# A change to a kernel

A Trainium2 kernel in raw Bass. Each change is traced through the code before it is run; then its result is given, and at the end why.

## The inputs

From the reference program:

~~~python
D_MODEL = 1024
BATCH = 1
SEQ = 1024
DEPTH = 1
DEC_BATCH = 8
DEC_SEQ = 4
PAST_LEN = 4096
PAGE_SIZE = 128
D_MIX = D_MODEL
HG_WIDTH = D_MIX // 2
HG_HEADS = 4
HG_DK = HG_WIDTH // HG_HEADS
HG_DV = HG_DK
HG_CHUNK = 64
NSA_WIDTH = D_MIX - HG_WIDTH
NSA_HEADS = 8
NSA_DK = NSA_WIDTH // NSA_HEADS
NSA_KV_HEADS = 2
NSA_GROUP = NSA_HEADS // NSA_KV_HEADS
CMP_STRIDE = 16
CMP_BLOCK = 32
CMP_PARTS = CMP_BLOCK // CMP_STRIDE
CMP_HIDDEN = 4 * NSA_DK
SLC_BLOCK = 64
SLC_TOPK = 16
WINDOW = 512
WIN_QBLOCK = 128
SLC_QBLOCK = 16
N_KV_SLOTS = 4
D_FF = 2816
CONV_W = 3
EPS = 1e-6
COL_KV = N_KV_SLOTS * NSA_KV_HEADS * NSA_DK
COL_WIN = 2 * NSA_KV_HEADS * NSA_DK
COL_GATE = 3 * NSA_HEADS
SPLITS = (HG_WIDTH, HG_WIDTH, HG_WIDTH, HG_WIDTH, NSA_WIDTH, COL_KV, COL_WIN, COL_GATE)
D_IN = 4 * HG_WIDTH + NSA_WIDTH + COL_KV + COL_WIN + COL_GATE
kernel_name = "hgrn2_nsa_convffn_hybrid_step"
_drawn_inputs = setup_inputs
def setup_inputs(seed: int = 0) -> dict:
    key = jax.random.key(seed)
    ks = jax.random.split(key, 24)
    f32 = jnp.float32
    nrm = lambda k, shape, scale=1.0: scale * jax.random.normal(k, shape, f32)
    n_pages = PAST_LEN // PAGE_SIZE
    n_used = DEC_BATCH * n_pages
    n_pool = n_used + n_used // 4
    win_len = min(WINDOW, PAST_LEN)
    page_table = jax.random.permutation(ks[3], n_pool)[:n_used].reshape(DEC_BATCH, n_pages).astype(jnp.int32)
    return {
        "x_prompt": nrm(ks[0], (BATCH, SEQ, D_MODEL)),
        "x_sample": nrm(ks[1], (DEC_BATCH, DEC_SEQ, D_MODEL)),
        "cache_nsa_kv": nrm(ks[2], (DEPTH, n_pool, PAGE_SIZE, N_KV_SLOTS, NSA_KV_HEADS, NSA_DK)),
        "cache_win_kv": nrm(ks[4], (DEPTH, DEC_BATCH, win_len, 2, NSA_KV_HEADS, NSA_DK)),
        "state_hgrn": nrm(ks[5], (DEPTH, DEC_BATCH, HG_HEADS, HG_DK, HG_DV), 0.3),
        "state_ffn_conv": nrm(ks[6], (DEPTH, DEC_BATCH, CONV_W - 1, D_FF)),
        "page_table": page_table,
        "norm1": 1.0 + nrm(ks[7], (DEPTH, D_MODEL), 0.05),
        "w_in": nrm(ks[8], (DEPTH, D_MODEL, D_IN), D_MODEL ** -0.5),
        "hg_lb_logits": nrm(ks[9], (DEPTH + 1, HG_WIDTH)),
        "hg_norm": 1.0 + nrm(ks[10], (DEPTH, HG_WIDTH), 0.05),
        "cmp_pe": nrm(ks[11], (DEPTH, 2, CMP_PARTS, CMP_STRIDE, NSA_DK), 0.5),
        "cmp_w1": nrm(ks[12], (DEPTH, 2, CMP_PARTS, CMP_STRIDE, NSA_DK, CMP_HIDDEN), (CMP_BLOCK * NSA_DK) ** -0.5),
        "cmp_w2": nrm(ks[13], (DEPTH, 2, CMP_HIDDEN, NSA_DK), CMP_HIDDEN ** -0.5),
        "w_out": nrm(ks[14], (DEPTH, D_MIX, D_MODEL), D_MIX ** -0.5),
        "norm2": 1.0 + nrm(ks[15], (DEPTH, D_MODEL), 0.05),
        "w_gate": nrm(ks[16], (DEPTH, D_MODEL, D_FF), D_MODEL ** -0.5),
        "w_val": nrm(ks[17], (DEPTH, D_MODEL, D_FF), D_MODEL ** -0.5),
        "conv_w": nrm(ks[18], (DEPTH, CONV_W, D_FF), CONV_W ** -0.5),
        "conv_b": nrm(ks[19], (DEPTH, D_FF), 0.02),
        "w_down": nrm(ks[20], (DEPTH, D_FF, D_MODEL), D_FF ** -0.5),
        "norm_f": 1.0 + nrm(ks[21], (D_MODEL,), 0.05),
    }
def setup_inputs(seed=0):
    import zlib
    import numpy as np
    out = dict(_drawn_inputs(seed))
    spreads = {}
    factors = {'conv_b': 5.743}
    for name, (base, spread) in spreads.items():
        noise = np.random.default_rng([zlib.crc32(name.encode()), seed]).standard_normal(out[name].shape)
        drawn = base * np.exp(spread * noise) if base else spread * noise
        out[name] = jnp.asarray(drawn.astype(out[name].dtype))
    for name, factor in factors.items():
        out[name] = (out[name] * factor).astype(out[name].dtype)
    return out
~~~

## The kernel

This version passes the check below. Parts that the changes do not touch are left out, as marked.

~~~python
from contextlib import ExitStack
import concourse.bass as bass
from concourse import mybir
F32 = mybir.dt.float32
F32R = mybir.dt.float32r
I32 = mybir.dt.int32
U32 = mybir.dt.uint32
ALU = mybir.AluOpType
ACT = mybir.ActivationFunctionType
AX = mybir.AxisListType
P = 128
D = 1024
KD = D // P
# ... lines 14 to 16 left out
TOK = T + DT
NT = T // P + 1
HGW = 512
HH = 4
NH, NG, DK = 8, 2, 64
# ... lines 22 to 27 left out
QW = D // 4
# ... lines 29 to 32 left out
NCP = T // 16
# ... lines 34 to 36 left out
    def __init__(self, eng, sem, base=0):
        self.eng, self.sem, self.base, self.n = eng, sem, base, 0
# ... lines 39 to 71 left out
def project_in(nc, io, keep, scratch, consts_sb):
    qh, fg, qn = keep["qh"], keep["fg"], keep["qn"]
# ... lines 74 to 79 left out
    LW = D_IN - 6 * HGW
# ... lines 81 to 90 left out
    with ExitStack() as ctx:
        sb = lambda name, shape: ctx.enter_context(nc.sbuf_tensor(name, shape, F32))
        sem = lambda name: ctx.enter_context(nc.semaphore(name))
        xin = sb("xin", [P, 3, D])
        xn = sb("xn", [P, 2, D])
# ... lines 96 to 98 left out
        g1 = sb("g1", [P, KD])
        two = lambda name, shape: ctx.enter_context(nc.sbuf_tensor(name, shape, F32R))
        xH, xL = two("xH", [P, KD, TOK]), two("xL", [P, KD, TOK])
        raw = sb("raw1", [P, KD, LW])
        wH, wL = two("wH1", [P, 2, KD, LW]), two("wL1", [P, 2, KD, LW])
        stage = sb("stage", [P, 4, LW])
        sq = stage[:].rearrange("p s n -> p (s n)")[:, 0:D]
# ... lines 106 to 114 left out
        w_in_s = consts_sb["soft"]["p1_w_in0"]
        xH_ready, wH_ready, wL_ready = sem("p1_xH_ready"), sem("p1_wH_ready"), sem("p1_wL_ready")
# ... lines 117 to 119 left out
        cached = consts_sb["soft"]["p1_cached"]
        def rows(t):
            return P if t < NT - 1 else DT
        def evacuate(eng, u, kind, g, a, n0, nw, copy):
            eng.wait_ge(unit_ready, u + 1)
            b = bank[u % 8]
            if kind == "fm" and g < 4:
                copy((qh, fg)[g // 2][:, 2 * (g % 2) + a, n0:n0 + nw], b[:, 0:nw]).then_inc(kept[u % 2], 1)
            elif kind == "fm":
                a += 2 * (g % 2)
                copy(qn[:, 2 * a, n0:n0 + nw], b[0:64, 0:nw])
                copy(qn[:, 2 * a + 1, n0:n0 + nw], b[64:128, 0:nw]).then_inc(kept[u % 2], 1)
            else:
# ... lines 133 to 136 left out
                copy(stage[0:r, j % 4, 0:nw], b[0:r, 0:nw]).then_inc(kept[u % 2], 1)
        def high_part(j):
# ... lines 139 to 142 left out
            nc.scalar.copy(wH[:, j % 2, :, 0:w], raw[:, :, 0:w]).then_inc(wH_ready, 1)
        def rest(j):
            w = GROUPS[j][1]
            nc.vector.wait_ge(wH_ready, j + 1)
            nc.vector.tensor_tensor(wL[:, j % 2, :, 0:w], raw[:, :, 0:w], wH[:, j % 2, :, 0:w].bitcast(F32), ALU.subtract
                                    ).then_inc(wL_ready, 1)
# ... lines 149 to 169 left out
        def _(pool):
            for j, (c, w) in enumerate(GROUPS):
                if j >= 1:
                    pool.wait_ge(wL_ready, j)
                pool.dma_start(raw[:, :, 0:w], io["w_in"][0].rearrange("(k p) n -> p k n", p=P)[:, :, c:c + w]).then_inc(w_in_s, 16)
# ... lines 175 to 177 left out
        def _(act):
# ... lines 179 to 189 left out
            for u, (kind, g, a, n0, nw) in enumerate(units):
                if u in group_start and group_of(u) + 1 < len(GROUPS):
                    high_part(group_of(u) + 1)
                if u % 2 == 1:
                    evacuate(act, u, kind, g, a, n0, nw, lambda o, i: nc.scalar.copy(o, i))
        @block.vector
        def _(dve):
            nc.vector.memset(ss[:], 1.0).then_inc(ss_ready, 1)
            dve.wait_ge(g1_in, 16)
            for t in range(NT):
                r = rows(t)
                dve.wait_ge(ss_ready, t + 2)
                nc.vector.tensor_scalar(rstd[0:r, t:t + 1], ss[0:r, t:t + 1], 1.0 / D, EPS, ALU.mult, ALU.add).then_inc(rstd_ready, 1)
# ... lines 203 to 208 left out
                for h in range(2):
# ... lines 210 to 215 left out
                    for k in range(4):
                        last = nc.vector.scalar_tensor_tensor(xL[:, 4 * h + k, t * P:t * P + r], src[:, k, 0:r],
                                                              g1[:, 4 * h + k:4 * h + k + 1],
                                                              xH[:, 4 * h + k, t * P:t * P + r].bitcast(F32), ALU.mult, ALU.subtract)
# ... lines 220 to 222 left out
            for u, (kind, g, a, n0, nw) in enumerate(units):
# ... lines 224 to 228 left out
        def _(pe):
# ... lines 230 to 242 left out
            for u, (kind, g, a, n0, nw) in enumerate(units):
                j = group_of(u)
                if u == group_start[j]:
                    pe.wait_ge(wL_ready, j + 1)
                if u >= 8:
                    pe.wait_ge(kept[u % 2], (u - 8) // 2 + 1)
                for k in range(KD):
                    for part, (wp, xp) in enumerate(((wH, xH), (wL, xH), (wH, xL))):
                        flags = {"start": k + part == 0, "stop": k == KD - 1 and part == 2}
                        if kind == "fm":
                            last = nc.tensor.matmul(bank[u % 8][:, 0:nw], wp[:, j % 2, k, a * P:(a + 1) * P], xp[:, k, n0:n0 + nw], **flags)
                        else:
                            r = rows(a)
                            last = nc.tensor.matmul(bank[u % 8][0:r, 0:nw], xp[:, k, a * P:a * P + r], wp[:, j % 2, k, 0:nw], **flags)
                last.then_inc(unit_ready, 1)
HALVES = (64, 32, 16, 8, 4, 2, 1)
def hgrn(nc, io, keep, scratch, consts_sb):
    qh, fg = keep["qh"], keep["fg"]
# ... lines 261 to 263 left out
    with ExitStack() as ctx:
        sb = lambda name, shape: ctx.enter_context(nc.sbuf_tensor(name, shape, F32))
        sem = lambda name: ctx.enter_context(nc.semaphore("p2_" + name))
# ... lines 267 to 316 left out
        def _(sp):
# ... lines 318 to 325 left out
            sp.dma_start(scratch["q_T"], keep["qn"][:]).then_inc(qT_out, 16)
# ... lines 327 to 351 left out
        def _(pool):
            pool.wait_ge(qT_out, 16)
            pool.dma_start(keep["w1"][:].rearrange("p k q s h -> p (k q s) h"),
                           io["cmp_w1"][0].rearrange("k q (s u) d h -> (u d) (k q s) h", u=2)).then_inc(consts_sb["soft"]["p3_w1_in"], 16)
        @block.scalar
        def _(act):
# ... lines 358 to 368 left out
            with act.Fori(0, HH) as h:
# ... lines 370 to 372 left out
                nc.scalar.copy(A[:], row(fg)).then_inc(copied, 1)
                nc.scalar.copy(Q[:], row(qh)).then_inc(copied, 1)
                nc.scalar.copy(K[:], row(kk)).then_inc(copied, 1)
                nc.scalar.copy(vd[:], v_tok[0:DT, NC, bass.ds(h * P, P)]).then_inc(copied, 1)
# ... lines 377 to 380 left out
                for l, half in enumerate(HALVES):
# ... lines 382 to 384 left out
                for j in range(2):
                    act.wait_ge(keT_ready, 3 * h + j + 1)
                    nc.scalar.copy(KEt[:, 4 * j:4 * j + 4, :], pa[j][:]).then_inc(keT_kept, 1)
                act.wait_ge(keT_ready, 3 * h + 3)
                nc.scalar.copy(KEtd[:], pd[0:DT, 384:512]).then_inc(keT_kept, 1)
                for c in range(NC):
                    act.wait_ge(o_ready, NC * h + c + 1)
                    nc.scalar.copy(o_tok[:, c, bass.ds(h * P, P)], po[c % 2][:, 0:P]).then_inc(o_kept, 1)
                act.wait_ge(oTd_ready, h + 1)
                nc.scalar.copy(oTd[:], pd[:, 128:160]).then_inc(oTd_kept, 1)
                act.wait_ge(od_ready, h + 1)
                nc.scalar.copy(o_tok[0:DT, NC, bass.ds(h * P, P)], pd[0:DT, 256:384]).then_inc(o_kept, 1)
# ... lines 397 to 402 left out
        def _(dve):
# ... lines 404 to 406 left out
            step(nc.vector.tensor_tensor(lgt[:], lgt[:], lmax[:].unsqueeze(1).to_broadcast([P, 2, HH]), ALU.subtract))
# ... lines 408 to 423 left out
            with dve.Fori(0, HH) as h:
# ... lines 425 to 427 left out
                nc.vector.tensor_tensor(ch(KE), ch(A)[:, :, P - 1:P].to_broadcast([P, NC, P]), ch(A), ALU.subtract)
                nc.vector.tensor_tensor(dc(KE), dc(A)[:, :, DS - 1:DS].to_broadcast([P, DB, DS]), dc(A), ALU.subtract).then_inc(d_ready, 1)
                for l, half in enumerate(HALVES):
                    a, w = halves(A, half), halves(W[:, l, :], half)
                    mid = a[:, :, half - 1:half].to_broadcast([P, a.shape[1], half])
                    nc.vector.tensor_tensor(w[:, :, 0:half], mid, a[:, :, 0:half], ALU.subtract)
                    nc.vector.tensor_tensor(w[:, :, half:], a[:, :, half:], mid, ALU.subtract).then_inc(d_ready, 1)
# ... lines 435 to 439 left out
                for l, half in enumerate(HALVES):
# ... lines 441 to 541 left out
def sample_attention(nc, io, keep, scratch, consts_sb):
    ident = consts_sb["ident"]
    kcT_p, vc_p = keep["kcT_p"], keep["vc_p"]
# ... lines 545 to 547 left out
    with ExitStack() as ctx:
        sb = lambda name, shape, dt=F32: ctx.enter_context(nc.sbuf_tensor("a3_" + name, shape, dt))
        sem = lambda name: ctx.enter_context(nc.semaphore("p3_" + name))
        sb("w1_place", W1_SHAPE)
        w1 = keep["w1"]
# ... lines 553 to 600 left out
        part = sb("part", [P, 1])
# ... lines 602 to 606 left out
        (page_in, small_in, w_in1, xp_in, idx_ready, setup_step, setup_done, bias_ready, bias_kept, kn_ready, kn_kept,
         prompt_done, gates_ready) = (sem(n) for n in (
             "page_in", "small_in", "w_in", "xp_in", "idx_ready", "setup_step", "setup_done", "bias_ready", "bias_kept",
             "kn_ready", "kn_kept", "prompt_done", "gates_ready"))
        w_carry = sem("w_carry")
        x_in = [consts_sb["soft"][f"p3_x_in{i}"] for i in range(4)]
# ... lines 613 to 624 left out
        def move_pairs(who, kv, q, rows, copy):
            src = tb[who][:].rearrange("p (s u c) -> p s u c", s=2, u=2)
            for g in range(NG):
                for u in range(2):
                    last = copy(XT[kv][64 * u:64 * u + 64, 2 * q:2 * q + 2, g, 0:rows], src[64 * g:64 * g + 64, :, u, 0:rows])
            last.then_inc(kept[who], 1)
        def move_transposed(eng, who, b, e, copy):
            eng.wait_ge(tr_ready, 24 * b + e + 9)
            if 4 <= e < 8 or 12 <= e < 16:
                if e % 4 >= 2:
                    eng.wait_ge(s_done, 8 * b + 4 * (e // 8) + e % 4 - 1)
                copy(KsT[who][:].rearrange("p s c -> p (s c)"), tb[who][:]).then_inc(kept[who], 1)
            else:
                move_pairs(who, (e // 8 if e < 16 else (e - 16) // 4), e % 4, P, copy)
# ... lines 639 to 649 left out
        def _(sp):
# ... lines 651 to 653 left out
            sp.dma_start(part[:], io["c_part"]).then_inc(page_in, 16)
# ... lines 655 to 686 left out
        def _(act):
# ... lines 688 to 690 left out
            nc.scalar.copy(bias[:], st[0][:, 0:4]).then_inc(bias_kept, 1)
            for e in range(1, 8, 2):
                act.wait_ge(tr_ready, e + 1)
                move_pairs(1, e // 4, e % 4, NCP, nc.scalar.copy)
# ... lines 695 to 703 left out
            nc.scalar.copy(vc_p[0:NCP - 1].rearrange("p g d -> p (g d)"), tb[1][0:NCP - 1, 0:P]).then_inc(c_vc, 1)
            act.wait_ge(w_done, 1)
            with act.Fori(0, DB // 2) as i:
                for j in range(2):
                    b = 2 * i + j
                    move = lambda *groups: [move_transposed(act, 1, b, e, nc.scalar.copy) for e in groups]
# ... lines 710 to 731 left out
                    nc.scalar.copy(vc[:, 0].rearrange("p g d -> p (g d)"), tb[1][:, 0:P])
                    nc.scalar.copy(vc[0:P - 1, 1].rearrange("p g d -> p (g d)"), tb[1][0:P - 1, P:2 * P]).then_inc(c_vc, 1)
        @block.vector
        def _(dve):
# ... lines 736 to 738 left out
            step(nc.vector.tensor_scalar(pagef[:], pagef[:], 8.0, part[:, 0:1], ALU.mult, ALU.add))
# ... lines 740 to 759 left out
            with dve.Fori(0, DB // 2) as i:
                for j in range(2):
# ... lines 762 to 843 left out
                    for k in range(2):
                        last = nc.vector.tensor_tensor(cc[:, k, :].rearrange("p (q r) -> p q r", r=R),
                                                       c0[:, k, :].unsqueeze(2).to_broadcast([P, 8, R]),
                                                       cb[1][:, 0:32].rearrange("p (q r) -> p q r", r=R), ALU.subtract)
# ... lines 848 to 864 left out
        def _(pe):
            pe.wait_ge(consts_sb["soft"]["p3_w1_in"], 16)
# ... lines 867 to 1066 left out
def prompt_attention(nc, io, keep, scratch, consts_sb):
    ident = consts_sb["ident"]
    kcT_p, vc_p = keep["kcT_p"], keep["vc_p"]
# ... lines 1070 to 1092 left out
    with ExitStack() as ctx:
        sb = lambda name, shape: ctx.enter_context(nc.sbuf_tensor("a4_" + name, shape, F32))
        sem = lambda name: ctx.enter_context(nc.semaphore("p4_" + name))
# ... lines 1096 to 1121 left out
        def move_group(eng, i, k, copy):
# ... lines 1123 to 1126 left out
            copy(PT[k % 2][0:rows, 0:n, :], pt[k % 2][0:rows, 0:n, :]).then_inc(kept[k % 2], 1)
        def move_keys(eng, e, copy):
            a, g, half = e // 4, e // 2 % 2, e % 2
            eng.wait_ge(kT_ready, e + 1)
            copy(KT[:, a, g, 512 * half:512 * half + 512], pt[e % 2][0:64].rearrange("p b c -> p (b c)")).then_inc(kT_kept[e % 2], 1)
        @block.sync
        def _(sp):
# ... lines 1134 to 1142 left out
            sp.dma_start(scratch["o_mix"][0:T, HGW:D].rearrange("(t p) n -> p t n", p=P), o[:]).then_inc(o_out, 16)
            sp.wait_ge(o_out, 16)
        @block.scalar
        def _(act):
# ... lines 1147 to 1153 left out
            with act.Fori(0, NH // 2) as i:
# ... lines 1155 to 1164 left out
                for it in items:
                    if it.n + 1 < NI:
                        probabilities(items[it.n + 1])
                    for k in it.groups:
                        if k % 2 == 1:
                            move_group(act, i, k, nc.scalar.copy)
        @block.vector
        def _(dve):
# ... lines 1173 to 1180 left out
            with dve.Fori(0, NH // 2) as i:
# ... lines 1182 to 1185 left out
                def maximum(it):
                    s = ps[it.n % 2]
                    dve.wait_ge(s_ready, NI * i + it.n + 1)
                    if it.kind == CMP:
# ... lines 1190 to 1194 left out
                        nc.vector.tensor_tensor(Pr[it.n % 2][:, 0:NQ * NBK].rearrange("p (t n) -> p t n", t=NQ), s3,
                                                nmc[:, it.j, :].unsqueeze(2).to_broadcast([P, NQ, NBK]), ALU.subtract).then_inc(max_ready, 1)
# ... lines 1197 to 1238 left out
                finish_kind(pending)
                assert cstep.n == n_cmp and kstep.n == n_kind and at["masked"] == n_masked
        @block.tensor
        def _(pe):
            pe.wait_ge(kv_in, 16)
            for e in range(8):
                a, g, half = e // 4, e // 2 % 2, e % 2
                if e >= 2:
                    pe.wait_ge(kT_kept[e % 2], e // 2)
                for b in range(4):
                    last = nc.tensor.transpose(pt[e % 2][0:64, b, :], kv[:, 4 * half + b, 256 * a + DK * g:256 * a + DK * g + DK], ident[:])
                last.then_inc(kT_ready, 1)
            pe.wait_ge(kT_kept[0], 4)
            pe.wait_ge(kT_kept[1], 4)
            pe.sem_inc(pv_ready, 2)
            with pe.Fori(0, NH // 2) as i:
                grp = i // 2
                def scores(it):
                    s = ps[it.n % 2]
                    pe.wait_ge(e_ready, NI * i + it.n + 1)
                    if it.qt == 0 and it.kind == SLC:
                        pe.wait_ge(q_in[it.j], 16 * i + 16)
                    pe.sem_inc(w_carry, 1)
                    if it.kind == CMP:
                        for t in range(NQ):
                            last = nc.tensor.matmul(s[:, NBK * t:NBK * t + NBK], q[:, it.j, t * P:t * P + P],
                                                    kcT_p[:, bass.ds(grp, 1), :].rearrange("p o n -> p (o n)"), start=True, stop=True)
                    else:
                        w = len(it.blocks) * P
                        for c in range(0, w, 512):
                            n = min(512, w - c)
                            keys = KT[:, it.kind - 1, bass.ds(grp, 1), it.k0 * P + c:it.k0 * P + c + n].rearrange("p o n -> p (o n)")
                            last = nc.tensor.matmul(s[:, c:c + n], q[:, it.j, it.qt * P:it.qt * P + P], keys, start=True, stop=True)
                    last.then_inc(s_ready, 1)
                def turn(k):
                    it, a, n = groups[k]
                    if a == 0:
                        pe.wait_ge(e_ready, NI * i + it.n + 3)
                    pe.wait_ge(kept[k % 2], NGR // 2 * i + k // 2 + 1)
                    if it.kind == CMP:
                        pe.sem_inc(w_carry, 1)
                    for b in range(n):
                        if it.kind == CMP:
                            last = nc.tensor.transpose(pt[k % 2][0:NBK, b, :], Pr[it.n % 2][:, NBK * (a + b):NBK * (a + b) + NBK], ident[:])
                        else:
                            last = nc.tensor.transpose(pt[k % 2][:, b, :], Pr[it.n % 2][:, P * (a + b):P * (a + b) + P], ident[:])
                    last.then_inc(t_ready, 1)
                def values(k):
                    it, a, n = groups[k]
                    if it.qt == 0 and a == 0:
                        pe.wait_ge(kind_done, NKD * i + it.c + 1)
                    pe.wait_ge(kept[k % 2], NGR // 2 * i + k // 2 + 2)
                    if it.kind == CMP:
                        pe.sem_inc(w_carry, 1)
                    for b in range(n):
                        if it.kind == CMP:
                            last = nc.tensor.matmul(pv[it.c % 2][:, a + b, :], PT[k % 2][0:NBK, b, :],
                                                    vc_p[:, bass.ds(grp, 1), :].rearrange("p o d -> p (o d)"), start=True, stop=True)
                        else:
                            last = nc.tensor.matmul(pv[it.c % 2][:, it.qt, :], PT[k % 2][:, b, :],
                                                    kv[:, it.blocks[a + b], bass.ds(grp * DK + (256 * (it.kind - 1) + P), DK)],
                                                    start=(a + b == 0), stop=(a + b == len(it.blocks) - 1))
                    last.then_inc(pv_ready, 1)
                scores(items[0])
                for it in items:
                    if it.n + 1 < NI:
                        scores(items[it.n + 1])
                    for k in it.groups:
                        turn(k)
                        if k > 0:
                            values(k - 1)
                values(NGR - 1)
def rows_of(t):
    return P if t < NT - 1 else DT
def project_out(nc, io, keep, scratch, consts_sb):
    ident, hH, hL = consts_sb["ident"], keep["hH"], keep["hL"]
# ... lines 1315 to 1333 stand in the diff
                             "xs_ready", "hT_ready", "hT_kept"))
        hH_ready = sem("hH_ready")
        block = ctx.enter_context(nc.Block())
        @block.sync
        def _(sp):
            sp.dma_start(g2[:], io["norm2"].rearrange("a (k p) -> p (a k)", p=P), allow_slow_non_contiguous=True).then_inc(g2_in, 16)
            for t in range(NT):
                r = rows_of(t)
                if t >= 3:
                    sp.wait_ge(x1_ready, 2 * (t - 2))
                sp.dma_start(o[0:r, t % 3, :], scratch["o_mix"][t * P:t * P + r, :]).then_inc(o_in[t % 3], 16)
                src = io["x_prompt"][0, t * P:(t + 1) * P, :] if t < NT - 1 else io["x_sample"].rearrange("b t d -> (b t) d")
# ... lines 1346 to 1352 stand in the diff
                pool.dma_start(scratch["x1"][t * P:t * P + r, :], x1[0:r, t % 2, :]).then_inc(x1_out[t % 2], 16)
            pool.wait_ge(x1_out[0], 16 * 5)
# ... lines 1355 to 1367 stand in the diff
                nc.scalar.activation(sq[0:r, :], x1[0:r, t % 2, :], ACT.Square, accum_out=ss[0:r, t:t + 1]).then_inc(ss_ready, 1)
                act.wait_ge(ms_ready, t + 1)
# ... lines 1370 to 1376 stand in the diff
                nc.vector.tensor_scalar(ss[0:r, t:t + 1], ss[0:r, t:t + 1], 1.0 / D, EPS, ALU.mult, ALU.add).then_inc(ms_ready, 1)
                dve.wait_ge(root_ready, t + 1)
                nc.vector.reciprocal(rt[0:r, t:t + 1], rt[0:r, t:t + 1]).then_inc(rstd_ready, 1)
                dve.wait_ge(rstd_ready, t + 1)
                if t >= 2:
                    dve.wait_ge(hT_ready, 2 * (t - 1))
                nc.vector.tensor_scalar(xs[0:r, t % 2, :], x1[0:r, t % 2, :], rt[0:r, t:t + 1], None, ALU.mult).then_inc(xs_ready, 1)
            def keep_hT(t):
                r = rows_of(t)
                for h in range(2):
                    dve.wait_ge(hT_ready, 2 * t + h + 1)
                    nc.vector.tensor_tensor(hH[:, 4 * h:4 * h + 4, t * P:t * P + r], th[h][:, :, 0:r],
                                            g2[:, 4 * h:4 * h + 4].unsqueeze(2).to_broadcast([P, 4, r]), ALU.mult).then_inc(hH_ready, 1)
                    dve.wait_ge(hH_ready, 2 * t + h + 1)
                    for k in range(4):
                        last = nc.vector.scalar_tensor_tensor(hL[:, 4 * h + k, t * P:t * P + r], th[h][:, k, 0:r],
# ... lines 1393 to 1400 stand in the diff
                        dve.wait_ge(x1_out[t % 2], 16 * (t // 2))
                        dve.wait_ge(xs_ready, t - 1)
                    dve.wait_ge(y_ready, 2 * t + h + 1)
                    nc.vector.tensor_tensor(x1[0:r, t % 2, 512 * h:512 * h + 512], py[2 * (t % 2) + h][0:r, :],
                                            x[0:r, t % 3, 512 * h:512 * h + 512], ALU.add).then_inc(x1_ready, 1)
                norm(t)
                if t >= 1:
                    keep_hT(t - 1)
            keep_hT(NT - 1)
        @block.tensor
        def _(pe):
            def turn_o(t):
                r = rows_of(t)
# ... lines 1414 to 1420 stand in the diff
            def turn_h(t):
                r = rows_of(t)
                pe.wait_ge(xs_ready, t + 1)
                for h in range(2):
                    if t >= 1:
                        pe.wait_ge(hT_kept, 2 * (t - 1) + h + 1)
                    for k in range(4):
# ... lines 1428 to 1445 stand in the diff
            turn_h(NT - 1)
def feed_forward(nc, io, keep, scratch, consts_sb):
    ident, y, wd, small_tail = consts_sb["ident"], keep["y"], keep["wd"], keep["tail_tok"]
    hH, hL = keep["hH"], keep["hL"]
    NF = FF // P
    UW = 2 + T + DB * (2 + DS)
    PARTS = [(0, 352), (352, 352), (704, 352)]
    with ExitStack() as ctx:
        sb = lambda name, shape: ctx.enter_context(nc.sbuf_tensor("a6_" + name, shape, F32))
        sem = lambda name: ctx.enter_context(nc.semaphore("p6_" + name))
        aT = sb("aT", [P, NF, TOK])
        raw, wH, wL = keep["raw"], keep["wH"], keep["wL"]
        U = [sb(f"U{i}", [P, UW]) for i in range(2)]
        C = sb("C", [P, TOK])
        flat = aT[:].rearrange("p f t -> p (f t)")
        small, past = flat[0:4, 0:FF], flat[0:2 * DB, FF:2 * FF]
        cw = sb("cw", [P, NF, 4])
        pastT = sb("pastT", [P, NF, 2 * DB])
        tails = sb("tails", [P, NF, 2 * DB + 2])
        cwj = sb("cwj", [P, 2, 4])
        ss, rt = sb("ss", [P, NT]), sb("rt", [P, NT])
        bank = [ctx.enter_context(nc.psum_tensor(f"f{i}", [P, 512], F32)) for i in range(8)]
        (small_in, cw_ready, cw_kept, past_kept, wd_free, u_ready, v_ready, u_kept, c_step, c_ready, g_ready, a_ready) = (
            sem(n) for n in ("small_in", "cw_ready", "cw_kept", "past_kept", "wd_free", "u_ready", "v_ready", "u_kept", "c_step",
                             "c_ready", "g_ready", "a_ready"))
        wH_ready, wL_ready, wd_half = sem("wH_ready"), sem("wL_ready"), sem("wd_half")
        wu_in = [sem("wu_in0"), sem("wu_in1")]
        wd_in = [consts_sb["soft"][f"p6_wd_in{i}"] for i in range(2)]
        (x1_in, nf_in, d_ready, y_ready, ss_ready, ms_ready, root_ready, out_step, out_ready, y_out, t_ready, t_kept, t_out) = (
            sem(n) for n in ("x1_in", "nf_in", "d_ready", "y_ready", "ss_ready", "ms_ready", "root_ready", "out_step", "out_ready",
                             "y_out", "t_ready", "t_kept", "t_out"))
        junk = U[0][:, 0:D]
        normf = U[1][:, 0:D]
        block = ctx.enter_context(nc.Block())
        prompt = lambda u, s: u[:, s:s + T]
        sample = lambda u, s: u[:, 2 + T:].rearrange("p (b t) -> p b t", b=DB)[:, :, s:s + DS]
        def finish(t):
            dve = nc.vector
            r = rows_of(t)
            dve.wait_ge(ss_ready, t + 1)
            nc.vector.tensor_scalar(ss[0:r, t:t + 1], ss[0:r, t:t + 1], 1.0 / D, EPS, ALU.mult, ALU.add).then_inc(ms_ready, 1)
            dve.wait_ge(root_ready, t + 1)
            nc.vector.reciprocal(rt[0:r, t:t + 1], rt[0:r, t:t + 1]).then_inc(out_step, 1)
            if t == 0:
                dve.wait_ge(nf_in, 16)
            dve.wait_ge(out_step, t + 1)
            nc.vector.scalar_tensor_tensor(y[0:r, t, :], y[0:r, t, :], rt[0:r, t:t + 1], normf[0:r], ALU.mult, ALU.mult).then_inc(out_ready, 1)
        @block.sync
        def _(sp):
            sp.dma_start(small[0:3, :], io["conv_w"][0]).then_inc(small_in, 16)
            sp.dma_start(small[3:4, :], io["conv_b"]).then_inc(small_in, 16)
            sp.dma_start(past, io["state_ffn_conv"][0].rearrange("b t f -> (b t) f")).then_inc(small_in, 16)
            wg = io["w_gate"][0].rearrange("(k p) n -> p k n", p=P)
            wv = io["w_val"][0].rearrange("(k p) n -> p k n", p=P)
            with sp.Fori(0, NF) as f:
                for a, w in enumerate((wg, wv)):
                    sp.wait_ge(wL_ready, 2 * f + a + 1)
                    sp.dma_start(raw[:, a], w[:, :, bass.ds(f * P, P)]).then_inc(wu_in[a], 16)
            sp.wait_ge(v_ready, NF + 2)
            for f0, f1 in ((0, NF // 4), (NF // 4, NF // 2)):
                sp.dma_start(wd[:, 0, f0:f1], io["w_down"][0].rearrange("(f p) n -> p f n", p=P)[:, f0:f1, 0:QW]).then_inc(wd_half, 16)
            sp.dma_start(y[:, 0:NT - 1, :], scratch["x1"][0:T].rearrange("(t p) n -> p t n", p=P)).then_inc(x1_in, 16)
            sp.dma_start(y[0:DT, NT - 1, :], scratch["x1"][T:TOK]).then_inc(x1_in, 16)
            sp.wait_ge(a_ready, NF + 1)
            sp.dma_start(normf, io["norm_f"].rearrange("(a n) -> a n", a=1).to_broadcast([P, D])).then_inc(nf_in, 16)
            sp.wait_ge(t_kept, 6)
            sp.dma_start(io["cv_p"][0, 0], small_tail[0:2, :]).then_inc(t_out, 16)
            sp.dma_start(io["cv_s"][0].rearrange("b t f -> (b t) f"), small_tail[2:18, :]).then_inc(t_out, 16)
            for t in range(NT):
                sp.wait_ge(out_ready, t + 1)
                dst = io["y_prompt"][0, t * P:(t + 1) * P, :] if t < NT - 1 else io["y_sample"].rearrange("b t d -> (b t) d")
                sp.dma_start(dst, y[0:rows_of(t), t, :]).then_inc(y_out, 16)
            sp.wait_ge(t_out, 32)
            sp.wait_ge(y_out, 16 * NT)
        @block.gpsimd
# ... lines 1521 to 1529 left out
        def _(act):
            act.wait_ge(cw_ready, 2)
            nc.scalar.copy(pastT[:].rearrange("p f t -> p (f t)"), bank[7][:, 0:NF * 2 * DB]).then_inc(past_kept, 1)
            def high_part(f, a):
                act.wait_ge((u_ready, v_ready)[a], f + 2)
                act.wait_ge(wu_in[a], 16 * f + 16)
                nc.scalar.copy(wH[:, a].rearrange("p k n -> p (k n)"), raw[:, a].rearrange("p k n -> p (k n)")).then_inc(wH_ready, 1)
            def gate_tile(f, j, more):
# ... lines 1538 to 1541 left out
                nc.scalar.copy(U[j][:, 2:354], bank[0][:, 0:352])
                nc.scalar.copy(U[j][:, 354:706], bank[1][:, 0:352])
                nc.scalar.copy(U[j][:, 706:T + 2], bank[2][:, 0:320])
                nc.scalar.copy(sample(U[j], 2), bank[2][:, 320:352].rearrange("p (b t) -> p b t", b=DB)).then_inc(u_kept, 1)
# ... lines 1546 to 1556 left out
            for q in range(6):
                act.wait_ge(t_ready, q + 1)
                n = min(4, NF - 4 * q)
                nc.scalar.copy(small_tail[:, 512 * q:512 * q + P * n], bank[6 + q % 2][0:18, 0:P * n]).then_inc(t_kept, 1)
            for t in range(NT):
                r = rows_of(t)
# ... lines 1563 to 1571 left out
        def _(dve):
# ... lines 1573 to 1580 left out
            dve.sem_inc(wL_ready, 2)
            def rest(f, a):
                dve.wait_ge(wH_ready, 2 * f + a + 1)
                nc.vector.tensor_tensor(wL[:, a], raw[:, a], wH[:, a].bitcast(F32), ALU.subtract).then_inc(wL_ready, 1)
            def product_tile(f, j, more):
# ... lines 1586 to 1606 left out
                for n, (c0, w) in enumerate(PARTS):
# ... lines 1608 to 1623 left out
            for c in range(4):
                for t in range(NT):
                    r = rows_of(t)
                    n_y += 1
                    dve.wait_ge(d_ready, n_y)
                    dst = y[0:r, t, c * QW:(c + 1) * QW]
                    nc.vector.tensor_tensor(dst, dst, bank[t % 3][0:r, 0:QW], ALU.add).then_inc(y_ready, 1)
                    if c == 3 and t >= 1:
                        finish(t - 1)
            finish(NT - 1)
        @block.tensor
        def _(pe):
            pe.wait_ge(small_in, 48)
            for f in range(NF):
                last = nc.tensor.transpose(bank[6][:, 4 * f:4 * f + 4], small[:, f * P:(f + 1) * P], ident[0:4, 0:4])
            last.then_inc(cw_ready, 1)
            for f in range(NF):
                last = nc.tensor.transpose(bank[7][:, 16 * f:16 * f + 16], past[:, f * P:(f + 1) * P], ident[0:16, 0:16])
            last.then_inc(cw_ready, 1)
            pe.wait_ge(cw_kept, 1)
            pe.sem_inc(u_ready, 2)
            pe.sem_inc(v_ready, 2)
            pe.wait_ge(a_ready, 1)
            with pe.Fori(0, NF // 2) as i:
                for j in range(2):
                    f = 2 * i + j
                    pe.wait_ge(g_ready, f + 1)
                    for a in range(2):
                        pe.wait_ge(wL_ready, 2 * f + a + 3)
                        if a == 1:
                            pe.wait_ge(a_ready, f + 1)
                        for n, (c0, w) in enumerate(PARTS):
                            for k in range(KD):
                                for part, (wp, hp) in enumerate(((wH, hH), (wH, hL), (wL, hH))):
                                    last = nc.tensor.matmul(bank[3 * a + n][:, 0:w], wp[:, a, k, :], hp[:, k, c0:c0 + w],
                                                            start=(k + part == 0), stop=(k == KD - 1 and part == 2))
                        last.then_inc((u_ready, v_ready)[a], 1)
            n_d = 0
            for c in range(4):
                if c == 0:
                    pe.wait_ge(wd_half, 32)
                else:
                    pe.wait_ge(wd_in[c % 2], 16 * (c // 2 + 1))
                if c == 0:
                    pe.wait_ge(a_ready, NF + 1)
                for t in range(NT):
                    r = rows_of(t)
                    if n_d >= 3:
                        pe.wait_ge(y_ready, n_d - 2)
                    for f in range(NF):
                        if n_d == 0 and f == NF // 2:
                            pe.wait_ge(wd_in[0], 16)
                        last = nc.tensor.matmul(bank[t % 3][0:r, 0:QW], aT[:, f, t * P:t * P + r], wd[:, c % 2, f, :],
                                                start=(f == 0), stop=(f == NF - 1))
                    last.then_inc(d_ready, 1)
                    n_d += 1
                    if c == 0 and t < 6:
                        if t >= 2:
                            pe.wait_ge(t_kept, t - 1)
                        for k in range(min(4, NF - 4 * t)):
                            last = nc.tensor.transpose(bank[6 + t % 2][0:18, k * P:(k + 1) * P], tails[:, 4 * t + k, :], ident[:])
                        last.then_inc(t_ready, 1)
def clear_semaphores(nc, first):
    with nc.Block() as block:
        @block.vector
        def _(dve):
            dve.sem_clear(range(first, 256))
def hybrid_step(nc, io):
    with ExitStack() as ctx:
        sb = lambda name, shape: ctx.enter_context(nc.sbuf_tensor(name, shape, F32))
        scratch = {
            "z_tok": nc.dram_tensor("z_tok", [TOK, 1816], F32).ap(),
            "q_T": nc.dram_tensor("q_T", [64, NH, TOK], F32).ap(),
            "x1": nc.dram_tensor("x1", [TOK, D], F32).ap(),
            "o_mix": nc.dram_tensor("o_mix", [TOK, D], F32).ap(),
        }
        consts = {"ident": sb("ident", [P, P]), "in": ctx.enter_context(nc.semaphore("ident_in"))}
        with nc.Block() as block:
            @block.sync
            def _(sp):
# ... lines 1704 to 1710 stand in the diff
        with ExitStack() as mid:
            keep["kcT_p"] = mid.enter_context(nc.sbuf_tensor("kcT_p", [DK, NG, NCP - 1], F32))
            keep["vc_p"] = mid.enter_context(nc.sbuf_tensor("vc_p", [NCP - 1, NG, DK], F32))
            with ExitStack() as later:
                keep["w1"] = later.enter_context(nc.sbuf_tensor("w1", W1_SHAPE, F32))
            with ExitStack() as low:
                keep["qn"] = low.enter_context(nc.sbuf_tensor("qn", [64, NH, TOK], F32))
                keep["qh"] = low.enter_context(nc.sbuf_tensor("qh", [P, HH, TOK], F32))
                keep["fg"] = low.enter_context(nc.sbuf_tensor("fg", [P, HH, TOK], F32))
                project_in(nc, io, keep, scratch, consts)
                clear_semaphores(nc, first)
                hgrn(nc, io, keep, scratch, consts)
            clear_semaphores(nc, first)
            sample_attention(nc, io, keep, scratch, consts)
            clear_semaphores(nc, first)
            prompt_attention(nc, io, keep, scratch, consts)
        with ExitStack() as high:
            at = lambda stack, name, shape, dt=F32: stack.enter_context(nc.sbuf_tensor(name, shape, dt))
            with ExitStack() as later:
                keep["y"] = at(later, "y", [P, NT, D])
                keep["wd"] = at(later, "wd", [P, 2, FF // P, QW])
                keep["tail_tok"] = at(later, "tail_tok", [2 * DB + 2, FF])
            keep["hH"] = at(high, "hH", [P, KD, TOK], F32R)
            at(high, "behind_hH", [P, NT * D - KD * TOK])
            keep["hL"] = at(high, "hL", [P, KD, TOK], F32R)
            keep["raw"] = at(high, "raw", [P, 2, KD, P])
            keep["wH"] = at(high, "wH", [P, 2, KD, P], F32R)
            keep["wL"] = at(high, "wL", [P, 2, KD, P], F32R)
            clear_semaphores(nc, first)
            project_out(nc, io, keep, scratch, consts)
            clear_semaphores(nc, first)
            feed_forward(nc, io, keep, scratch, consts)
_INS = ["x_prompt", "x_sample", "cache_nsa_kv", "cache_win_kv", "state_hgrn", "state_ffn_conv", "page_table", "norm1", "w_in",
        "hg_lb_logits", "hg_norm", "cmp_pe", "cmp_w1", "cmp_w2", "w_out", "norm2", "w_gate", "w_val", "conv_w", "conv_b",
        "w_down", "norm_f"]
_OUTS = {"y_prompt": (1, T, D), "y_sample": (DB, DS, D), "kv_p": (1, 1, T, 4, 2, 64), "kv_s": (1, DB, DS, 4, 2, 64),
         "win_p": (1, 1, WIN, 2, 2, 64), "win_s": (1, DB, WIN, 2, 2, 64), "hg_p": (1, 1, HH, 128, 128),
         "hg_s": (1, DB, HH, 128, 128), "cv_p": (1, 1, 2, FF), "cv_s": (1, DB, 2, FF)}
def kernel(**inputs):
    import numpy as _np
    import concourse.bacc as _bacc
    from concourse import mybir as _mybir
    from concourse.bass_utils import run_bass_kernel_spmd as _run
    nc = _bacc.Bacc("TRN2", target_bir_lowering=False, num_devices=1)
    arrays, io = {}, {}
    for name in _INS:
        a = _np.ascontiguousarray(inputs[name])
        arrays[f"in_{name}"] = a
        io[name] = nc.dram_tensor(f"in_{name}", a.shape, _mybir.dt.from_np(a.dtype), kind="ExternalInput").ap()
    for name, a in shape_constants().items():
        arrays[name] = a
        io[name] = nc.dram_tensor(name, a.shape, _mybir.dt.from_np(a.dtype), kind="ExternalInput").ap()
    for name, shape in _OUTS.items():
        io[name] = nc.dram_tensor(f"out_{name}", shape, _mybir.dt.float32, kind="ExternalOutput").ap()
    hybrid_step(nc, io)
    r = _run(nc, [arrays], core_ids=[0])
    return tuple(r.results[0][f"out_{name}"] for name in _OUTS)
~~~

## The check

Each version is built for the chip and then run in the instruction-level simulator with its race detector on. The run must end, and the outputs must be finite and agree with the reference within bounds. A version can fail by a data race, a semaphore race, a deadlock, NaN or inf, wrong values, a read of memory that it has not written, or a refusal by the build. The simulator fills memory that was never written with NaN and refuses most reads of bytes that still belong to an earlier tile.

## Change 1, to the kernel above

~~~diff
--- before.py
+++ after.py
@@ -1315,19 +1315,22 @@
     with ExitStack() as ctx:
         sb = lambda name, shape: ctx.enter_context(nc.sbuf_tensor("a5_" + name, shape, F32))
         sem = lambda name: ctx.enter_context(nc.semaphore("p5_" + name))
-        w = sb("w", [P, KD, D])
+        wH5, wL5 = (ctx.enter_context(nc.sbuf_tensor(n, [P, KD, D], F32R)) for n in ("wH5", "wL5"))
+        raw = keep["raw"][:].rearrange("p a k n -> p a (k n)")
         o = sb("o", [P, 3, D])
         x = sb("x", [P, 3, D])
         x1 = sb("x1", [P, 2, D])
         xs = sb("xs", [P, 2, D])
-        oT = sb("oT", [P, 2, KD, P])
+        oH, oL = keep["wH"], keep["wL"]
         sq = sb("sq", [P, D])
         ss, rt, g2 = sb("ss", [P, NT]), sb("rt", [P, NT]), sb("g2", [P, KD])
         to = [ctx.enter_context(nc.psum_tensor(f"to{i}", [P, 4, P], F32)) for i in range(2)]
         py = [ctx.enter_context(nc.psum_tensor(f"py{i}", [P, 512], F32)) for i in range(4)]
         th = [ctx.enter_context(nc.psum_tensor(f"th{i}", [P, 4, P], F32)) for i in range(2)]
         soft = consts_sb["soft"]
-        w_in, g2_in, x1_out = soft["p5_w_in"], sem("g2_in"), [soft["p5_x1_out0"], soft["p5_x1_out1"]]
+        w_in = [soft["p5_w_in0"], soft["p5_w_in1"]]
+        wH_ready, wL_ready, oL_ready = sem("wH_ready"), sem("wL_ready"), sem("oL_ready")
+        g2_in, x1_out = sem("g2_in"), [soft["p5_x1_out0"], soft["p5_x1_out1"]]
         o_in = [sem(f"o_in{i}") for i in range(3)]
         (oT_ready, oT_kept, y_ready, x1_ready, ss_ready, ms_ready, root_ready, rstd_ready, xs_ready, hT_ready, hT_kept) = (
             sem(n) for n in ("oT_ready", "oT_kept", "y_ready", "x1_ready", "ss_ready", "ms_ready", "root_ready", "rstd_ready",
@@ -1346,7 +1349,10 @@
                 sp.dma_start(x[0:r, t % 3, :], src).then_inc(o_in[t % 3], 16)
         @block.gpsimd
         def _(pool):
-            pool.dma_start(w[:], io["w_out"][0].rearrange("(k p) n -> p k n", p=P)).then_inc(w_in, 16)
+            for k in range(KD):
+                if k >= 2:
+                    pool.wait_ge(wL_ready, k - 1)
+                pool.dma_start(raw[:, k % 2], io["w_out"][0, k * P:(k + 1) * P, :]).then_inc(w_in[k % 2], 16)
             for t in range(NT):
                 r = rows_of(t)
                 pool.wait_ge(x1_ready, 2 * t + 2)
@@ -1355,13 +1361,21 @@
             pool.wait_ge(x1_out[1], 16 * 4)
         @block.scalar
         def _(act):
-            for t in range(NT):
+            for k in range(KD):
+                act.wait_ge(w_in[k % 2], 16 * (k // 2 + 1))
+                nc.scalar.copy(wH5[:, k], raw[:, k % 2]).then_inc(wH_ready, 1)
+            def high_of_o(t):
                 r = rows_of(t)
                 for h in range(2):
                     act.wait_ge(oT_ready, 2 * t + h + 1)
                     if h == 0 and t >= 2:
                         act.wait_ge(y_ready, 2 * (t - 1))
-                    nc.scalar.copy(oT[:, t % 2, 4 * h:4 * h + 4, 0:r], to[h][:, :, 0:r]).then_inc(oT_kept, 1)
+                    nc.scalar.copy(oH[:, t % 2, 4 * h:4 * h + 4, 0:r], to[h][:, :, 0:r]).then_inc(oT_kept, 1)
+            high_of_o(0)
+            for t in range(NT):
+                r = rows_of(t)
+                if t + 1 < NT:
+                    high_of_o(t + 1)
                 act.wait_ge(x1_ready, 2 * t + 2)
                 if t >= 1:
                     act.wait_ge(ss_ready, t)
@@ -1370,7 +1384,16 @@
                 nc.scalar.activation(rt[0:r, t:t + 1], ss[0:r, t:t + 1], ACT.Sqrt).then_inc(root_ready, 1)
         @block.vector
         def _(dve):
+            for k in range(KD):
+                dve.wait_ge(wH_ready, k + 1)
+                nc.vector.tensor_tensor(wL5[:, k], raw[:, k % 2], wH5[:, k].bitcast(F32), ALU.subtract).then_inc(wL_ready, 1)
             dve.wait_ge(g2_in, 16)
+            def rest_of_o(t):
+                r = rows_of(t)
+                for h in range(2):
+                    dve.wait_ge(oT_kept, 2 * t + h + 1)
+                    nc.vector.tensor_tensor(oL[:, t % 2, 4 * h:4 * h + 4, 0:r], to[h][:, :, 0:r],
+                                            oH[:, t % 2, 4 * h:4 * h + 4, 0:r].bitcast(F32), ALU.subtract).then_inc(oL_ready, 1)
             def norm(t):
                 r = rows_of(t)
                 dve.wait_ge(ss_ready, t + 1)
@@ -1393,8 +1416,11 @@
                                                               g2[:, 4 * h + k:4 * h + k + 1],
                                                               hH[:, 4 * h + k, t * P:t * P + r].bitcast(F32), ALU.mult, ALU.subtract)
                     last.then_inc(hT_kept, 1)
+            rest_of_o(0)
             for t in range(NT):
                 r = rows_of(t)
+                if t + 1 < NT:
+                    rest_of_o(t + 1)
                 dve.wait_ge(o_in[t % 3], 32 * (t // 3 + 1))
                 for h in range(2):
                     if h == 0 and t >= 2:
@@ -1414,7 +1440,7 @@
                 pe.wait_ge(o_in[t % 3], 32 * (t // 3 + 1))
                 for h in range(2):
                     if t >= 1:
-                        pe.wait_ge(oT_kept, 2 * (t - 1) + h + 1)
+                        pe.wait_ge(oL_ready, 2 * (t - 1) + h + 1)
                     for k in range(4):
                         last = nc.tensor.transpose(to[h][:, k, 0:r], o[0:r, t % 3, (4 * h + k) * P:(4 * h + k + 1) * P], ident[0:r, 0:r])
                     last.then_inc(oT_ready, 1)
@@ -1428,18 +1454,20 @@
                         last = nc.tensor.transpose(th[h][:, k, 0:r], xs[0:r, t % 2, (4 * h + k) * P:(4 * h + k + 1) * P], ident[0:r, 0:r])
                     last.then_inc(hT_ready, 1)
             turn_o(0)
-            pe.wait_ge(w_in, 16)
             for t in range(NT):
                 r = rows_of(t)
                 if t + 1 < NT:
                     turn_o(t + 1)
-                pe.wait_ge(oT_kept, 2 * t + 2)
+                pe.wait_ge(oL_ready, 2 * t + 2)
                 for h in range(2):
                     if t >= 2:
                         pe.wait_ge(x1_ready, 2 * (t - 2) + h + 1)
                     for k in range(KD):
-                        last = nc.tensor.matmul(py[2 * (t % 2) + h][0:r, :], oT[:, t % 2, k, 0:r], w[:, k, 512 * h:512 * h + 512],
-                                                start=(k == 0), stop=(k == KD - 1))
+                        if t == 0 and h == 0:
+                            pe.wait_ge(wL_ready, k + 1)
+                        for part, (op, wp) in enumerate(((oH, wH5), (oH, wL5), (oL, wH5))):
+                            last = nc.tensor.matmul(py[2 * (t % 2) + h][0:r, :], op[:, t % 2, k, 0:r], wp[:, k, 512 * h:512 * h + 512],
+                                                    start=(k + part == 0), stop=(k == KD - 1 and part == 2))
                     last.then_inc(y_ready, 1)
                 if t >= 1:
                     turn_h(t - 1)
@@ -1704,7 +1732,7 @@
                 sp.dma_start(consts["ident"][:], io["c_ident"]).then_inc(consts["in"], 16)
                 sp.wait_ge(consts["in"], 16)
         consts["soft"] = {n: ctx.enter_context(nc.semaphore(n)) for n in (
-            "p1_w_in0", "p1_cached", "p3_w1_in", "p3_x_in0", "p3_x_in1", "p3_x_in2", "p3_x_in3", "p5_w_in", "p5_x1_out0",
+            "p1_w_in0", "p1_cached", "p3_w1_in", "p3_x_in0", "p3_x_in1", "p3_x_in2", "p3_x_in3", "p5_w_in0", "p5_w_in1", "p5_x1_out0",
             "p5_x1_out1", "p6_wd_in0", "p6_wd_in1")}
         first = max(s.num for s in [consts["in"], *consts["soft"].values()]) + 1
         keep = {}
~~~

### Trace

1. The diff, hunk by hunk.
 - Allocation: `w` and `oT` go. `wH5` and `wL5` ([P, KD, D], F32R) come. `raw` is a view of `keep["raw"]`, and `oH`, `oL` are `keep["wH"]`, `keep["wL"]`. Semaphore `w_in` becomes a pair, and `wH_ready`, `wL_ready`, `oL_ready` are new.
 - Pool: eight DMAs into `raw[:, k % 2]`.
 - Scalar: weight copies into `wH5`, then `high_of_o` issued one tile ahead.
 - Vector: weight remainders into `wL5`, then `rest_of_o` issued one tile ahead.
 - Tensor: `turn_o` waits on `oL_ready`; each product becomes three F32R matmuls.
 - Soft list: `p5_w_in` becomes `p5_w_in0` and `p5_w_in1`.

2. Names and views. Do the borrowed buffers exist by then? `keep["raw"] = at(high, ...)`, `keep["wH"]` and `keep["wL"]` precede the call of `project_out`. `raw` is [128, 2, 8, 128], and `"p a k n -> p a (k n)"` gives [128, 2, 1024], which matches `io["w_out"][0, k * P:(k + 1) * P, :]`. `oH[:, t % 2, 4 * h:4 * h + 4, 0:r]` is [128, 4, r], as is `to[h][:, :, 0:r]`. The old `w` and `oT` have no remaining uses in the changed hunks.

3. Space per partition; the growth is 24 KiB, so it is added up. `hH` 33792, `behind_hH` (9216 - 8448) * 4 = 3072, `hL` 33792, and `raw`, `wH`, `wL` 24576 make 95232. The phase takes `wH5`, `wL5` 65536, `o` and `x` 24576, `x1` and `xs` 16384, `sq` 4096, and about 104 for the small ones: about 110696. `ident` adds 512. The total is about 206440 against about 208 KiB usable. The margin is about 6 KiB; the `later` tensors are released before `hH` is placed. PSUM stays at 2 + 4 + 2 = 8 banks.

4. Can a weight DMA overwrite `raw` before its readers end? k=0 and k=1 go to empty slots 0 and 1. k=2 waits `wL_ready >= 1`: the vector subtract of k=0 has completed, and it waited `wH_ready >= 1`, so the scalar read is over as well. k=5 waits for 4, covering k=3 in slot 1; k=7 waits for 6, covering k=5. Each slot is free when it is refilled.

5. Can `w_in` be met by a mixture? The Trainium skill's DMA page warns that two DMAs in flight on one semaphore can satisfy a wait early. Here k=2 is the next user of `w_in[0]`, issued only after `wL_ready >= 1`, by which time scalar has passed `w_in[0] >= 16`. For k=6 scalar waits 64 after four DMAs. One DMA per semaphore is in flight.

6. Are the clears safe? `first` is the maximum of the soft numbers plus one, and `p5_w_in1` is in that list. Nothing clears it, and it starts this phase at 0 with no earlier user. All eight loads are awaited by scalar inside the block.

7. Operand legality. `wH5` is written by a scalar copy and `wL5` by a vector subtract with `bitcast(F32)` on the read, so each F32R operand comes from a compute write. `oL` reads one PSUM input (`to[h]`) and one SBUF input (`oH`); the PSUM page permits one PSUM tensor input for the Vector engine. Both matmul operands are F32R, output is 512 fp32, one bank.

8. Bank `to[h]` has two readers. Do they collide? `rest_of_o` waits `oT_kept >= 2 * t + h + 1`, so vector reads `to[0]` for t=0 after scalar finished with it. While vector reads `to[0]`, scalar may read `to[1]`, a different bank. The next writer, `turn_o(1)`, waits `oL_ready >= 1` then `>= 2`; `turn_o(8)` waits 15 and 16. These follow both readers, so dropping `oT_kept` on the tensor engine loses nothing.

9. Reuse of the `oH` and `oL` slots. `high_of_o(2)` waits `y_ready >= 2`, the matmuls of t=0. Those followed `oL_ready >= 2`, so vector's read of `oH` slot 0 is also over. Does `rest_of_o(2)`, which has no `y_ready` wait, overwrite `oL` under a matmul? It waits `oT_kept >= 5`, incremented by a copy behind that same `y_ready` wait. For t=8 the wait is 14, the end of t=6. The order is transitive and holds.

10. Accumulation. In each bank `start` is true only at k=0, part=0, and `stop` only at k=7, part=2. The extra `wL_ready` waits at t=0, h=0 sit inside the group, with no other writer to that bank. h=1 and later tiles follow `wL_ready >= 8` in program order. The sum is oH·wH + oH·wL + oL·wH; only the product of the two remainders is missing, which is tiny.

11. Start-up deadlock? Scalar and vector handle the weights first, depending on pool and each other only. Pool's eight loads precede any `x1_ready` wait. PE meanwhile does `turn_o(0)`, and blocks in `turn_o(1)` on `oL_ready >= 1`; scalar `high_of_o(0)` and vector `rest_of_o(0)` release it.

12. Look-ahead deadlock, middle trip t=4. Vector `rest_of_o(5)` needs `oT_kept` 11 and 12. Scalar `high_of_o(5)` stands before its `x1_ready >= 10` wait and needs `y_ready >= 8` (t=3) and `turn_o(5)`. PE reaches `turn_o(5)` after its trip 3, whose `turn_h(2)` needs `xs_ready >= 3` and `hT_kept` up to 4, both from vector trips already finished. `turn_o(5)` needs `o_in[2] >= 64`; sync's t=5 loads wait `x1_ready >= 6`, vector's t=2. No edge returns to vector trip 4.

13. Last trip. At t=8 no look-ahead runs; r=32, `oL_ready >= 18` is reached by `rest_of_o(8)` in trip 7, and the matmul reads only the 32 columns written. `keep_hT(8)` pairs with `turn_h(8)`.

14. `x1` and `o` reuse. Sync's `x1_ready >= 2 * (t - 2)` still implies that the transposes of t-3 ended, through `y_ready`. The later phase reloads `raw`, `wH`, `wL` after a block end and a clear block.

15. Weighing. The riskiest new access is vector's write of `oL[:, t % 2]`, without its own `y_ready` wait; it is closed by `act.wait_ge(y_ready, 2 * (t - 1))` ahead of the `oT_kept` increment. Space fits by about 6 KiB. No fault was found, so the forecast is a pass.

Verdict before the run: it passes the check (chance of passing: 90 in 100).

### Result

The version passed the check.

## Why change 1 passed

A near version deadlocked:

~~~text
DeadlockException: Deadlock detected!
simulate(): machine quiescent with 48 timeline(s) still parked — deadlock:
  core 0 I-8406: parked on SemWait { wait: SyncWait { sync_type: semaphore, id: 118, ant_name: Some("p5_x1_ready"), wait_mode: sem_ge_imm, wait_value: Some(2), wait_reg: None }, receive_overhead_ns: 0 }
  core 0 I-8440: parked on SemWait { wait: SyncWait { sync_type: semaphore, id: 118, ant_name: Some("p5_x1_ready"), wait_mode: sem_ge_imm, wait_value: Some(2), wait_reg: None }, receive_overhead_ns: 8 }
[cut]
~~~

From that version to this one:

~~~diff
--- before.py
+++ after.py
@@ -1365,5 +1365,5 @@
                 act.wait_ge(w_in[k % 2], 16 * (k // 2 + 1))
                 nc.scalar.copy(wH5[:, k], raw[:, k % 2]).then_inc(wH_ready, 1)
-            for t in range(NT):
+            def high_of_o(t):
                 r = rows_of(t)
                 for h in range(2):
@@ -1372,4 +1372,9 @@
                         act.wait_ge(y_ready, 2 * (t - 1))
                     nc.scalar.copy(oH[:, t % 2, 4 * h:4 * h + 4, 0:r], to[h][:, :, 0:r]).then_inc(oT_kept, 1)
+            high_of_o(0)
+            for t in range(NT):
+                r = rows_of(t)
+                if t + 1 < NT:
+                    high_of_o(t + 1)
                 act.wait_ge(x1_ready, 2 * t + 2)
                 if t >= 1:
~~~

The fragile place is the one-tile look-ahead. Vector runs `rest_of_o(t + 1)` before the additions of tile t, which raise `x1_ready` to `2 * t + 2`. Scalar must therefore copy tile t+1 before `act.wait_ge(x1_ready, 2 * t + 2)`. In the passing version `high_of_o(0)` ahead of the loop and `high_of_o(t + 1)` ahead of that wait do this.

The near version copied tile t inline at the head of trip t. In trip 0, `oT_kept` reaches 2 and scalar parks on `x1_ready >= 2`. Vector finishes `rest_of_o(0)` and enters `rest_of_o(1)`, whose first wait is `oT_kept >= 3`. That increment is scalar's copy of tile 1, behind its park. The additions that would make `x1_ready` 2 stand behind vector's wait, so the cycle closes.

The message shows two instructions parked on `p5_x1_ready` at value 2. Three queues reach a wait of that value in this deadlock: scalar's and Pool's `pool.wait_ge(x1_ready, 2 * t + 2)` at t=0, and sync's `sp.wait_ge(x1_ready, 2 * (t - 2))` at t=3. The printed part names no engine, so it does not tell which two are shown, and vector's wait is not in it. The rule comes from the code: a wait must not precede, on its own queue, work on which the awaited increment depends.

The trace in hindsight. The forecast was right. Step 12 decided it: it placed `high_of_o(5)` before `x1_ready >= 10` and followed `rest_of_o(5)` through scalar, PE and sync without an edge back to vector trip 4. The near run confirms how much that placement matters, although step 15 ranked the `oL` overwrite as the riskiest access. Step 11 stopped at the release of `turn_o(1)` and did not carry trip 0 through `rest_of_o(1)`, where the near version stuck. The pass settles the space sum of step 3 for the build and the slot and bank orders of steps 4, 8 and 9 for the simulator; a chip was not run.

To carry over. When one engine is moved a tile ahead in a chain across engines, check at trip 0 that every engine feeding it produces tile 1 before waiting on anything that the advanced engine does later in tile 0.
